# A change to a kernel

A Trainium2 kernel in raw Bass. Each change is traced through the code before it is run; then its result is given, and at the end why.

## The inputs

From the reference program:

~~~python
D_MODEL = 1024
BATCH = 1
SEQ = 512
DEPTH = 2
DEC_BATCH = 1
DEC_SEQ = 32
PAST_LEN = 256
CHUNK = 64
Q_BLOCK = 128
H_A = 4
D_A = D_MODEL // 16
DV_A = 2 * D_A
ATT_WIDTH = H_A * DV_A
H_M = 4
D_M = D_MODEL // 16
ML_WIDTH = H_M * D_M
CONV_CH = D_MODEL // 4
CONV_K = 3
MIX_WIDTH = ATT_WIDTH + ML_WIDTH + CONV_CH
H_X = 4
D_X = D_MODEL // H_X
N_MEM = 256
D_FF = -(-8 * D_MODEL // (3 * 256)) * 256
NUM_BUCKETS = 32
MAX_DISTANCE = 128
EPS = 1e-6
IN_WIDTHS = (H_A * 2 * D_A, H_A * 2 * D_A, H_A * DV_A, ML_WIDTH, ML_WIDTH, ML_WIDTH, ML_WIDTH, H_M, H_M, CONV_CH, CONV_CH, CONV_CH)
IN_COLS = sum(IN_WIDTHS)
kernel_name = 'hybrid_streaming_encoder_step'
~~~

The reference program's inputs, by name, type and shape:

~~~text
x_prompt: float32 [1, 512, 1024]
x_sample: float32 [1, 32, 1024]
mem_prompt: float32 [1, 256, 1024]
cache_att_k: float32 [2, 1, 256, 4, 128]
cache_att_v: float32 [2, 1, 256, 4, 128]
cache_mem_k: float32 [2, 1, 256, 4, 256]
cache_mem_v: float32 [2, 1, 256, 4, 256]
state_mlstm_C: float32 [2, 1, 4, 64, 64]
state_mlstm_n: float32 [2, 1, 4, 64]
state_mlstm_m: float32 [2, 1, 4]
state_conv: float32 [2, 1, 2, 256]
norm_mix: float32 [2, 1024]
w_in: float32 [2, 1024, 3336]
mlstm_gate_bias: float32 [2, 2, 4]
conv_w: float32 [2, 3, 256]
lambda_params: float32 [2, 4, 64]
norm_att_heads: float32 [2, 512]
norm_mlstm_heads: float32 [2, 256]
w_out: float32 [2, 1024, 1024]
norm_cross: float32 [2, 1024]
w_cq: float32 [2, 1024, 1024]
w_ck: float32 [2, 1024, 1024]
w_cv: float32 [2, 1024, 1024]
w_co: float32 [2, 1024, 1024]
norm_ffn: float32 [2, 1024]
w_gate: float32 [2, 1024, 2816]
w_up: float32 [2, 1024, 2816]
w_down: float32 [2, 2816, 1024]
rel_bias: float32 [32, 4]
norm_final: float32 [1024]
~~~

## The kernel

This version passes the check below. Parts that the changes do not touch are left out, as marked.

~~~python
import math
from contextlib import ExitStack
import concourse.bass as bass
import numpy as np
from concourse import mybir
F32 = mybir.dt.float32
F32R = mybir.dt.float32r
I32 = mybir.dt.int32
ALU = mybir.AluOpType
ACT = mybir.ActivationFunctionType
AX = mybir.AxisListType
P = 128
D = 1024
KT = D // P
SEQ, DEC, PAST, N_MEM = 512, 32, 256, 256
DEPTH = 2
T = SEQ + DEC
HALF = T // 2
HALVES = ((0, HALF), (HALF, T))
H_A, D_A, DV_A = 4, 64, 128
H_M, D_M, L_M = 4, 64, 64
NC_M = SEQ // L_M + 1
TM = NC_M * L_M
HC = H_M * NC_M
H_X, D_X = 4, 256
D_FF = 2816
FT = D_FF // P
HID = 8
N_FF = -(-FT // HID)
DOWN = [f"down{f}" for f in range(N_FF)]
EPS = 1e-6
MASKED = -1e30
NQ = SEQ // P
OFF = {}
# ... lines 35 to 39 left out
ML_FILL = [("qa", 1), ("ka", 1)]
ATT_FILL = [("va", 1), ("ck", 0), ("qa", 2), ("ka", 2), ("va", 2), ("qa", 3), ("ka", 3), ("va", 3),
            ("ck", 1), ("cv", 0), ("ck", 2), ("ck", 3), ("cv", 1)]
TAIL_FILL = [("ck", 4), ("ck", 5)]
CROSS_FILL = [[("cq", 2), ("cq", 3), ("cv", 2)], [("cq", 4), ("cq", 5), ("ck", 6), ("ck", 7)],
              [("cq", 6), ("cq", 7), ("cv", 3)]]
FINISHED = (4, 5, 0, 1, 2, 3)
KORD = (0, 1, 4, 5, 6, 7, 2, 3)
C_ID, C_BLK, C_MASK, C_SEL, C_CHUNK = 0, 128, 256, 320, 576
C_ALL = 584
HP = H_M * (NC_M - 1)
GATE_ROWS = (11, 9, 10)
N_IN, U_ST, LAM_C, GB, M_IN, N_PAR = 36, 38, 42, 44, 46, 50
RAW, LA = 3, 1
NHL = LA + 2
# ... lines 55 to 71 left out
def lay_bias(rel_bias):
    rel = np.arange(SEQ)[None, :] - np.arange(P)[:, None] - (SEQ - P)
    n = np.abs(rel)
    f = np.float32
    large = 8 + (np.log(np.maximum(n, 1).astype(f) / f(8)) / f(math.log(128 / 8)) * f(8)).astype(np.int32)
    bucket = np.where(rel > 0, 16, 0) + np.where(n < 8, n, np.minimum(large, 15))
    out = np.ascontiguousarray(rel_bias[bucket].transpose(0, 2, 1))
    out[0:64, :, SEQ - 64:SEQ] = MASKED
    return out
# ... lines 81 to 108 left out
        for n, (before, behind) in enumerate(phases):
# ... lines 110 to 127 left out
    rows = [("params", 0), ("rows_scan", 0), ("rows_scan", 1), ("rows_last", 0), ("rows_carry", 0), ("rows_turn", 0), ("lam", 0), None]
# ... lines 129 to 174 left out
    def residual(kind, m0=0):
        for m in range(m0, KT):
            steps.extend(tile(kind, m))
            if m and kind not in DOWN[:-1]:
                steps.append(("stat", (kind, m - 1)))
        if kind not in DOWN[:-1]:
            steps.append(("stat", (kind, KT - 1)))
# ... lines 182 to 205 left out
    for ph, part in zip(rest, (o0[0], o0[1], o1[0], o1[1], None, o0[2], None, o1[2], None)):
# ... lines 207 to 220 left out
def banks_of(kind, j):
    banks = {"norm_sum": (2,), "norm": (2, 3),
             "rows_last": (1,), "rows_carry": (2,), "rows_turn": (0,),
             "ml_score": (0, 1, 2, 3), "ml_turn": (0, 1, 2, 3), "ml_state": (0, 2), "ml_out": (1, 3),
             "a_turn": (0, 2), "a_score": (0, 1), "a_prob": (2,), "a_mix": (3,),
             "f_sum": (2,), "f_scale": (2, 3), "x_prob": (2,), "x_mix": (2, 3)}
    if kind == "x_score":
        return (job(j) % 2,)
    return banks.get(kind, ())
def job(j):
    return (NQ + 1) * j[0] + j[1]
class Plan:
    def __init__(self):
        self.units, self.tiles, self.early = [], [], set()
        self.steps = [build_layer(l, self.units, self.tiles, self.early) for l in range(DEPTH)]
        self.layer_units = [1 + max(u for m, _, _, u in self.tiles if m == l) for l in range(DEPTH)]
        self.tile_of = {(l, k, j): (n, u) for n, (l, k, j, u) in enumerate(self.tiles)}
        self.slot_freed, freed = [], [0, 0]
        for n, (_, kind, _, _) in enumerate(self.tiles):
            freed[n % 2] += 1 if kind == "ck" else 2
            self.slot_freed.append(freed[n % 2])
        self.fills, self.filled_before = {}, {}
        fills = [0] * 4
        for l in range(DEPTH):
            for kind, j in self.steps[l]:
                self.filled_before[l, kind, j] = list(fills)
                for b in banks_of(kind, j):
                    fills[b] += 1
                    self.fills[l, kind, j, b] = fills[b]
PLAN = Plan()
SUMS = [[step for step in steps if step[0] in ("norm_sum", "f_sum")] for steps in PLAN.steps]
OUTS = [("y_fm", (P, KT, T)), ("k_fm", (DEPTH, H_A, P, T)), ("mk_fm", (DEPTH, P, KT, N_MEM)),
# ... lines 253 to 258 left out
EVEN_ODD = ((0, D_M), (D_M, P))
def ml_blocks(b):
    return [(b, c) for c in range(NC_M - 1)] if b < 2 else [(0, NC_M - 1), (1, NC_M - 1)]
def att_shape(i):
    return (P, P * i, P * (i + 1)) if i < NQ else (DEC, SEQ, PAST + DEC)
def hybrid_streaming_encoder_step(nc, dram, out):
    ctx = ExitStack()
    with ctx:
        ctx.enter_context(nc.allow_non_contiguous_dma(reason="a few short rows of parameters and states"))
        def sb(name, shape, dt=F32):
            return ctx.enter_context(nc.sbuf_tensor(name, shape, dt))
        def sem(name):
            return ctx.enter_context(nc.semaphore(name))
# ... lines 272 to 279 left out
        bias = sb("bias", [P, H_A, SEQ])
        const = sb("const", [P, C_ALL])
        ones = sb("ones", [P, L_M])
        sq = sb("sq", [P, 2, T])
# ... lines 284 to 286 left out
        par = sb("par", [P, DEPTH, N_PAR])
        ident = const[:, C_ID:C_ID + P]
        blk_ones = const[:, C_BLK:C_BLK + P]
        lam_s = sb("lam_s", [P, 2])
        lam = sb("lam", [P, 2])
# ... lines 292 to 294 left out
        dec = sb("dec", [P, 8])
        gcol = sb("gcol", [P, 2, NC_M])
        wcol = sb("wcol", [L_M, HC])
        m36 = sb("m36", [HC, 1])
        s_max = sb("s_max", [P, 3, 2])
        s_neg = sb("s_neg", [P, 3, 2])
        s_sum = sb("s_sum", [P, 3, 2])
        s_rec = sb("s_rec", [P, 3, 2])
        x_max = sb("x_max", [P, 3])
        x_neg = sb("x_neg", [P, 3])
        x_sum = sb("x_sum", [P, 3])
        x_rec = sb("x_rec", [P, 3])
        one_t = sb("one_t", [P, 1])
        sel = sb("sel", [P, 2, P], F32R)
        base = (nc.sbuf_usable_end - nc.sbuf_bytes_remaining + 31) // 32 * 32
        size = (nc.sbuf_usable_end - base) // 32 * 8
        top = [0]
        def region(name, shape, dt=F32, at=None):
            words = int(np.prod(shape[1:]))
            if at is None:
                at = top[0]
                top[0] += (words + 7) // 8 * 8
            assert at + words <= size, (name, at + words, size)
            return nc.alloc_sbuf_tensor_at(name, shape, dt, offset=base + 4 * at)
        mkT = region("mkT", [P, KT, N_MEM])
        mv = region("mv", [P, 2, D])
# ... lines 321 to 335 left out
        kh = region("kh", [P, 2, T])
        vh = region("vh", [P, T])
        at_vtok = top[0]
        vtok_a = region("vtok_a", [P, 2, NQ + 1, P])
        past_v = region("past_v", [P, 2, 2, P])
        past_kT = region("past_kT", [P, 2, PAST])
        at_kst = top[0]
        top[0] += 128
        at_m = top[0]
        cbuf = region("cbuf", [P, T])
        ubuf = region("ubuf", [P, T + 4])
        ybuf = region("ybuf", [P, T + 4])
        u_st = region("u_st", [P, 2, 2])
        u_out = region("u_out", [P, 2, 2, 2])
        gst = region("gst", [H_M, 2, TM], at=at_vtok)
        rows = region("rows", [HC, 14, L_M])
        rown = region("rown", [1, 128], at=at_kst)
        gate_hi = region("gate_hi", [HP, 3, L_M], F32R)
        gate_lo = region("gate_lo", [HP, 3, L_M], F32R)
        diag = region("diag", [P, 3, NC_M - 1, L_M], F32R)
        w_ml = region("w_ml", [P, 8, L_M], at=3008)
        s_ml = region("s_ml", [P, 8, L_M], at=3520)
        v_ml = region("v_ml", [P, 8, L_M], at=0)
        k_ml = region("k_ml", [P, 8, L_M], at=512)
        q_ml = region("q_ml", [P, 8, L_M], at=1024)
        dn = region("dn", [P, 8, L_M], at=1536)
# ... lines 362 to 383 left out
        def bank(name):
            return ctx.enter_context(nc.psum_tensor(name, [P, 512], F32))
        proj = [[bank(f"proj{s}{h}") for h in range(2)] for s in range(2)]
        wk = [bank(f"work{b}") for b in range(4)]
        raw_in = [sem(f"raw_in{r}") for r in range(RAW)]
        split_hi, split_lo = sem("split_hi"), sem("split_lo")
        unit_done = sem("unit_done")
        slot_free = [sem(f"slot_free{s}") for s in range(2)]
        full = [sem(f"full{b}") for b in range(4)]
        free = [sem(f"free{b}") for b in range(4)]
        own_dve, own_act = sem("own_dve"), sem("own_act")
        p_g, p_c, p_par, p_set, p_bias, p_m = (sem(n) for n in ("p_g", "p_c", "p_par", "p_set", "p_bias", "p_m"))
        p_sq, p_add, p_xh, p_xl, p_mh = (sem(n) for n in ("p_sq", "p_add", "p_xh", "p_xl", "p_mh"))
        p_x = [sem(f"p_x{c}") for c in range(KT // 2)]
        y_done, e_out = sem("y_done"), sem("e_out")
        class Signals:
            def __init__(self, l):
                def s(name):
                    return sem(f"{name}_{l}")
                self.loads_in, self.rows_spread, self.root_ready = s("loads_in"), s("rows_spread"), s("root_ready")
                self.xn_hi_s, self.xn_lo_s = s("xn_hi_s"), s("xn_lo_s")
                self.xg_hi_s, self.xg_lo_s = s("xg_hi_s"), s("xg_lo_s")
                self.sq_ready, self.sq_added, self.head_sq = s("sq_ready"), s("sq_added"), s("head_sq")
                self.pads_set, self.o_sig, self.biased = s("pads_set"), s("o_sig"), s("biased")
                self.ls_in, self.ls_out = s("ls_in"), s("ls_out")
                self.scan_done, self.carry_done = s("scan_done"), s("carry_done")
                self.gate_in, self.gate_exp = s("gate_in"), s("gate_exp")
                self.diag_done, self.conv_done = s("diag_done"), s("conv_done")
                self.lam_sums, self.lam_exp = s("lam_sums"), s("lam_exp")
                self.ml_exp, self.ml_h = s("ml_exp"), s("ml_h")
                self.past_in = [s("past_in0"), s("past_in1")]
                self.a_neg, self.a_exp, self.a_ready = s("a_neg"), s("a_exp"), s("a_ready")
                self.xmem_in = [s("xmem_in0"), s("xmem_in1")]
                self.x_negd, self.x_ready, self.xo_hi_s = s("x_negd"), s("x_ready"), s("xo_hi_s")
                self.hid_in, self.g_act_s, self.hid_hi_s, self.hid_lo_s = s("hid_in"), s("g_act_s"), s("hid_hi_s"), s("hid_lo_s")
                self.k_stored, self.mk_stored, self.mv_stored = s("k_stored"), s("mk_stored"), s("mv_stored")
                self.v_stored = [s("v_stored0"), s("v_stored1")]
                self.m_stored, self.stored = s("m_stored"), s("stored")
        signals = [Signals(l) for l in range(DEPTH)]
        units, tiles = PLAN.units, PLAN.tiles
        def mixers_stored(e, l):
            e.wait_ge(signals[l].stored, 16 * 8)
            e.wait_ge(signals[l].k_stored, 16 * H_A)
            for r in range(2):
                e.wait_ge(signals[l].v_stored[r], 32 * (H_A // 2))
        def head_tile(k):
            return att_o[:, k, :] if k < H_A else mq[:, k - H_A, 0:T] if k < 6 else oc[:, k - 6, :]
        def next_operand(name, l):
            g = {"out": par[:, l, 8:16], "co": par[:, l, 16:24], DOWN[-1]: par[:, l, 0:8]}[name]
            return (g, xn_hi, xn_lo) if name == DOWN[-1] else (g, xg_hi, xg_lo)
        def stat_at(j):
            return KT * ("out", "co", DOWN[-1]).index(j[0]) + j[1]
        def memory_stored(e, l):
            e.wait_ge(signals[l].mk_stored, 16 * H_X)
            e.wait_ge(signals[l].mv_stored, 16)
        def wide(w):
            return w.rearrange("p k c -> p (k c)").rearrange("p (k c) -> p k c", c=2 * P)
        def token_sums(pe, bank, x, columns):
            n = columns.shape[-1]
            for t in range(NQ):
                nc.tensor.matmul(bank[:, n * t:n * t + n], x[:, P * t:P * t + P], columns, start=True, stop=True)
            return nc.tensor.matmul(bank[0:DEC, n * NQ:n * NQ + n], x[:, SEQ:T], columns, start=True, stop=True)
        def inverse_root(v, settle, n):
            x, w, r = ms[:, 0:n], ms_work[:, 0:n], root[:, 0:n]
            settle(v.tensor_scalar(r.bitcast(I32), x.bitcast(I32), -0.5, float(0x5F3759DF), ALU.mult, ALU.add))
            for step in range(3):
                settle(v.tensor_tensor(w, x, r, ALU.mult))
                settle(v.scalar_tensor_tensor(out=w, in0=w, scalar=-0.5, in1=r, op0=ALU.mult, op1=ALU.mult))
                last = v.scalar_tensor_tensor(out=r, in0=w, scalar=1.5, in1=r, op0=ALU.add, op1=ALU.mult)
                if step < 2:
                    settle(last)
            return last
        def tile_full(e, l, kind, j):
            e.wait_ge(unit_done, PLAN.tile_of[l, kind, j][1] + 1)
        def tile_read(e, l, kind, j):
            n = PLAN.tile_of[l, kind, j][0]
            e.wait_ge(slot_free[n % 2], PLAN.slot_freed[n])
        def bank_full(e, l, kind, j, b):
            e.wait_ge(full[b], PLAN.fills[l, kind, j, b])
        def bank_read(e, l, kind, j, b):
            e.wait_ge(free[b], PLAN.fills[l, kind, j, b])
        def banks_free(e, l, kind, j, banks=None):
            for b in banks_of(kind, j) if banks is None else banks:
                if PLAN.filled_before[l, kind, j][b]:
                    e.wait_ge(free[b], PLAN.filled_before[l, kind, j][b])
        with nc.Block() as block:
            @block.sync
            def _(sp):
                def load(dst, src, s):
                    sp.dma_start(dst, src).then_inc(s, 16)
# ... lines 474 to 484 left out
                for l in range(DEPTH):
                    S = signals[l]
                    def weights(n):
                        if n < len(units):
                            if n >= RAW:
                                sp.wait_ge(split_lo, n - RAW + 1)
                            load(raw[:, n % RAW], dram["weights"][n].rearrange("p (k c) -> p k c", c=P), raw_in[n % RAW])
                    def to(name):
                        return out[name][l:l + 1]
                    def load_past(h):
                        r = h % 2
                        load(past_kT[:, r], dram["past_kT"][l, h], S.past_in[r])
                        load(past_v[:, r], dram["past_v"][l, h], S.past_in[r])
                    def load_memory(h):
                        r = h % 2
                        load(xkT[:, r], dram["mem_kT"][l, h], S.xmem_in[r])
                        load(xv[:, r], dram["mem_v"][l, h], S.xmem_in[r])
                    for kind, j in PLAN.steps[l]:
# ... lines 503 to 570 left out
                        elif kind == "y":
                            sp.wait_ge(y_done, j + 1)
                            load(out["y_fm"][:, j, :], y[:, j, :], e_out)
                for S in signals:
                    sp.wait_ge(S.stored, 16 * 8)
                    sp.wait_ge(S.m_stored, 32)
                    sp.wait_ge(S.k_stored, 16 * H_A)
                    sp.wait_ge(S.mk_stored, 16 * H_X)
                    sp.wait_ge(S.mv_stored, 16)
                    for r in range(2):
                        sp.wait_ge(S.v_stored[r], 32 * (H_A // 2))
                sp.wait_ge(e_out, 16 * KT)
            @block.tensor
            def _(pe):
                mm, tp = nc.tensor.matmul, nc.tensor.transpose
                for l in range(DEPTH):
                    S = signals[l]
                    def operand(u, k):
# ... lines 589 to 604 left out
                        if kind == "gates":
                            if l:
                                pe.wait_ge(signals[l - 1].xg_lo_s, 2 * KT + kk + 1)
                            else:
                                pe.wait_ge(p_xl, kk + 1)
# ... lines 610 to 645 left out
                    for kind, j in PLAN.steps[l]:
# ... lines 647 to 650 left out
                        elif kind == "norm_sum":
                            if j:
                                pe.wait_ge(S.sq_added, (KT - 1) * j)
                            elif l:
                                pe.wait_ge(signals[l - 1].sq_added, (KT - 1) * 3)
                            else:
                                pe.wait_ge(p_set, 1)
                                pe.wait_ge(p_add, KT - 1)
                            token_sums(pe, wk[2], ssum, ones[:, 0:1]).then_inc(full[2], 1)
                        elif kind in ("norm", "f_scale"):
                            if (l, kind, j) == (0, "norm", 0):
                                pe.wait_ge(p_c, 16)
                            pe.wait_ge(S.root_ready, SUMS[l].index(("norm_sum" if kind == "norm" else "f_sum", j)) + 1)
                            heads = 2 if kind == "f_scale" and j >= H_A else 1
                            width = P // heads
                            for n in range(heads):
                                o = slice(width * n, width * n + width)
                                c = heads * NQ + n
                                last = mm(wk[2][o, 0:DEC], root[0:DEC, c:c + 1].broadcast_to([DEC, width]), ident[0:DEC, 0:DEC],
                                          start=True, stop=True)
                            last.then_inc(full[2], 1)
                            for n in range(heads):
                                o = slice(width * n, width * n + width)
                                for t in range(NQ):
                                    c = heads * t + n
                                    last = mm(wk[3][o, P * t:P * t + P], root[:, c:c + 1].broadcast_to([P, width]), ident,
                                              start=True, stop=True)
                            last.then_inc(full[3], 1)
                        elif kind == "rows_last":
                            pe.wait_ge(S.scan_done, 1)
                            mm(wk[1][0:1, 0:HC], rows[:, 3, 63:64], ident[0:HC, 0:HC], start=True, stop=True)
                            mm(wk[1][0:1, 64:64 + HC], rows[:, 6, 63:64], ident[0:HC, 0:HC], start=True, stop=True).then_inc(full[1], 1)
                        elif kind == "rows_carry":
                            pe.wait_ge(S.carry_done, 1)
                            mm(wk[2][0:HC, 0:1], rown[0:1, 0:HC], one_t[0:1, 0:1], start=True, stop=True).then_inc(full[2], 1)
                        elif kind == "rows_turn":
                            pe.wait_ge(S.gate_exp, 3)
                            tp(wk[0][0:L_M, 0:HC], rows[:, 4, :], ident[0:HC, 0:HC])
                            tp(wk[0][0:L_M, 64:64 + HC], rows[:, 12, :], ident[0:HC, 0:HC]).then_inc(full[0], 1)
                        elif kind == "ml_score":
                            blocks = ml_blocks(j)
                            w = L_M * len(blocks)
                            pe.wait_ge(S.diag_done, 7 if l else 8)
                            def spread(bank, q, more):
                                if j < 2:
                                    k = P if more else D_M
                                    return mm(bank[:, 0:w], sel[0:k, j, :], diag[0:k, q], start=True, stop=True)
                                for n in range(2):
                                    last = mm(bank[:, L_M * n:L_M * n + L_M], const[HP:HC, C_SEL + P * n:C_SEL + P * n + P],
                                              rows[HP:HC, GATE_ROWS[q], :], start=True, stop=not more)
                                    if more:
                                        last = mm(bank[:, L_M * n:L_M * n + L_M], ident, const[:, C_MASK:C_MASK + L_M],
                                                  start=False, stop=True)
                                return last
                            if j == 0:
                                pe.wait_ge(S.pads_set, 1)
                                for n in range(6):
                                    tile_read(pe, l, "ml", n)
                            spread(wk[0], 0, True).then_inc(full[0], 1)
                            spread(wk[3], 1, False).then_inc(full[3], 1)
                            for n, (hp, c) in enumerate(blocks):
                                cc = slice(L_M * c, L_M * c + L_M)
                                for a, b in EVEN_ODD:
# ... lines 714 to 716 left out
                        elif kind == "ml_turn":
                            blocks = ml_blocks(j)
                            per = len(blocks) // 2
                            for src, b0 in ((mvv, 0), (mk, 2)):
                                for n, (hp, c) in enumerate(blocks):
                                    if n % per == 0:
                                        banks_free(pe, l, kind, j, [b0 + n // per])
# ... lines 724 to 805 left out
                        elif kind == "f_sum":
                            pe.wait_ge(S.head_sq, FINISHED.index(j) + 1)
                            token_sums(pe, wk[2], sq[:, 0, :], ones[:, 0:1] if j < H_A else const[:, C_BLK:C_BLK + P:D_M]).then_inc(full[2], 1)
                        elif kind == "x_score":
                            (h, i), r = j, j[0] % 2
# ... lines 811 to 839 left out
            def _(act):
# ... lines 841 to 853 left out
                for l in range(DEPTH):
                    S = signals[l]
                    def settle(ins):
                        own[0] += 1
                        ins.then_inc(own_act, 1)
                        act.wait_ge(own_act, own[0])
                    def split(n):
                        if n < len(units):
                            act.wait_ge(raw_in[n % RAW], 16 * (n // RAW + 1))
                            if n >= NHL:
                                act.wait_ge(unit_done, n - NHL + 1)
                            u = units[n]
                            nt = u["nk"] * u["m"] // P
                            af(w_hi[:, n % NHL, 0:nt, :], raw[:, n % RAW, 0:nt, :], ACT.Copy).then_inc(split_hi, 1)
# ... lines 868 to 891 left out
                    for kind, j in PLAN.steps[l]:
# ... lines 893 to 929 left out
                        elif kind == "rows_carry":
                            act.wait_ge(S.gate_in, 1)
                            af(rows[:, 9, :], rows[:, 7, :], ACT.Exp, bias=m36[:], scale=-1.0).then_inc(S.gate_exp, 1)
                            af(rows[:, 10, :], rows[:, 8, :], ACT.Exp, scale=-1.0).then_inc(S.gate_exp, 1)
                            af(rows[:, 12, :], rows[:, 4, :], ACT.Exp, bias=rows[:, 11, 63:64]).then_inc(S.gate_exp, 1)
                        elif kind == "lam":
                            act.wait_ge(S.lam_sums, 1)
# ... lines 937 to 944 left out
                        elif kind == "ml_turn":
                            per = len(ml_blocks(j)) // 2
                            for b in range(2):
                                bank_full(act, l, kind, j, b)
                                src = wk[b][0:L_M, 0:P * per].rearrange("p (n e v) -> p n e v", e=2, v=D_M)
                                af(v_ml[0:D_M, per * b:per * b + per, :], src[:, :, 0, :], ACT.Copy)
                                af(v_ml[D_M:P, per * b:per * b + per, :], src[:, :, 1, :], ACT.Copy).then_inc(free[b], 1)
                        elif kind == "a_turn":
                            h, r = j, j % 2
                            if h >= 2:
                                act.wait_ge(S.v_stored[r], 32 * (h // 2))
                            bank_full(act, l, kind, j, 2)
                            af(vtok_a[0:DEC, r, NQ, :], wk[2][0:DEC, 0:P], ACT.Copy).then_inc(free[2], 1)
                        elif kind == "a_exp":
                            m, q0, nk = att_shape(j[1])
                            p2 = job(j) % 3
                            act.wait_ge(S.a_neg, job(j) + 1)
                            for c in range(2):
                                af(s_a[0:m, p2, c, 0:nk], s_a[0:m, p2, c, 0:nk], ACT.Exp, bias=s_neg[0:m, p2, c:c + 1],
                                   accum_out=s_sum[0:m, p2, c:c + 1]).then_inc(S.a_exp, 1)
                        elif kind == "a_prob":
                            (h, i) = j
                            m, q0, nk = att_shape(i)
                            if j == (0, 0):
                                act.wait_ge(S.stored, 16 * 8)
                            bank_full(act, l, kind, j, 2)
                            p2 = job(j) % 2
                            if i < NQ:
                                af(aT[:, p2, 0:nk], wk[2][:, 0:nk], ACT.Copy).then_inc(free[2], 1)
                            else:
                                af(aT[:, p2, 0:2 * DEC], wk[2][:, 0:2 * DEC], ACT.Copy)
                                af(aT[0:DEC, p2, 2 * DEC:3 * DEC], wk[2][0:DEC, 2 * DEC:3 * DEC], ACT.Copy).then_inc(free[2], 1)
                        elif kind == "a_mix":
                            (h, i) = j
                            m, q0, nk = att_shape(i)
                            bank_full(act, l, kind, j, 3)
                            af(att_o[:, h, q0:q0 + m], wk[3][:, 0:m], ACT.Copy).then_inc(free[3], 1)
# ... lines 982 to 1024 left out
            def _(dve):
# ... lines 1026 to 1029 left out
                for k in range(KT):
                    if k == 2:
                        dve.wait_ge(split_hi, 1)
                        v.tensor_tensor(w_lo[:, 0], raw[:, 0], w_hi[:, 0].bitcast(F32), ALU.subtract).then_inc(split_lo, 1)
                    dve.wait_ge(p_xh, k + 1)
                    v.scalar_tensor_tensor(out=xn_lo[:, k, :], in0=xT[:, k, :], scalar=g_first[:, k:k + 1],
                                           in1=xn_hi[:, k, :].bitcast(F32), op0=ALU.mult, op1=ALU.subtract).then_inc(p_xl, 1)
                    if k:
                        dve.wait_ge(p_sq, k + 1)
# ... lines 1039 to 1041 left out
                for l in range(DEPTH):
                    S = signals[l]
                    def settle(ins):
                        own[0] += 1
                        ins.then_inc(own_dve, 1)
                        dve.wait_ge(own_dve, own[0])
                    def split(n):
                        if n < len(units):
                            dve.wait_ge(split_hi, n + 1)
                            u, r, s = units[n], n % RAW, n % NHL
                            nt = u["nk"] * u["m"] // P
                            v.tensor_tensor(w_lo[:, s, 0:nt, :], raw[:, r, 0:nt, :],
                                            w_hi[:, s, 0:nt, :].bitcast(F32), ALU.subtract).then_inc(split_lo, 1)
                    def evacuate(n):
                        u = units[n]
# ... lines 1057 to 1059 left out
                        def scaled(dst, by=1.0, rows=slice(0, P)):
                            for h, (a, b) in enumerate(HALVES):
                                src = proj[s][h][rows, 0:HALF]
                                if by == 1.0:
                                    last = v.tensor_tensor(dst[:, a:b], src, rstd[rows, a:b], ALU.mult)
                                else:
                                    last = v.scalar_tensor_tensor(out=dst[:, a:b], in0=src, scalar=by, in1=rstd[rows, a:b],
                                                                  op0=ALU.mult, op1=ALU.mult)
                                last.then_inc(slot_free[s], 1)
                            return last
# ... lines 1070 to 1119 left out
                        elif kind == "b":
# ... lines 1121 to 1123 left out
                            v.tensor_tensor(oc[:, j, SEQ:T], ybuf[:, SEQ + 2:T + 2], proj[s][1][:, k:HALF], ALU.mult).then_inc(slot_free[s], 1)
                            v.tensor_copy(u_out[:, j, 1, :], ubuf[:, T + 2:T + 4]).then_inc(S.conv_done, 1)
                        elif kind in ("out", "co", *DOWN):
                            for h, (a, b) in enumerate(HALVES):
# ... lines 1128 to 1132 left out
                        elif kind == "up":
# ... lines 1134 to 1137 left out
                            dve.wait_ge(S.hid_hi_s, j + 1)
                            v.tensor_tensor(hid_lo[:, j % HID, :], hid[:, j % 2, :], hid_hi[:, j % HID, :].bitcast(F32), ALU.subtract).then_inc(S.hid_lo_s, 1)
                    def roots(kind, j, width, heads):
                        n = (NQ + 1) * heads
                        m = n - heads
                        v.tensor_scalar(ms[:, 0:m], wk[2][:, 0:m], 1.0 / width, EPS, ALU.mult, ALU.add)
                        v.tensor_scalar(ms[0:DEC, m:n], wk[2][0:DEC, m:n], 1.0 / width, EPS, ALU.mult, ALU.add).then_inc(free[2], 1)
                        bank_read(dve, l, kind, j, 2)
                        inverse_root(v, settle, n).then_inc(S.root_ready, 1)
                    def scan(path, op):
                        for n, (a, b) in enumerate(zip(path, path[1:])):
                            d = 1 << n
                            v.tensor_copy(rows[:, b, 0:d], rows[:, a, 0:d])
                            settle(v.tensor_tensor(rows[:, b, d:L_M], rows[:, a, d:L_M], rows[:, a, 0:L_M - d], op))
                    for kind, j in PLAN.steps[l]:
# ... lines 1153 to 1160 left out
                        elif kind == "pads":
# ... lines 1162 to 1165 left out
                            v.memset(mk[:, :, T:TM], 0.0)
                            v.memset(mvv[:, :, T:TM], 0.0).then_inc(S.pads_set, 1)
                        elif kind == "mem_split":
                            dve.wait_ge(p_mh, j + 1)
                            v.tensor_tensor(mem_lo[:, 2 * j:2 * j + 2, :], m_in[:, 2 * j:2 * j + 2, :],
                                            mem_hi[:, 2 * j:2 * j + 2, :].bitcast(F32), ALU.subtract)
                        elif kind == "y":
                            if j == 0:
                                dve.wait_ge(S.xg_hi_s, 3 * KT)
                            v.tensor_tensor(y[:, j, :], y[:, j, :], rstd[:], ALU.mult).then_inc(y_done, 1)
                        elif kind == "norm_sum":
                            bank_full(dve, l, kind, j, 2)
# ... lines 1178 to 1181 left out
                        elif kind == "stat":
                            (name, k), (g, hi, lo), q = j, next_operand(j[0], l), stat_at(j)
                            if j == ("out", 0):
                                mixers_stored(dve, l)
                            if k:
                                dve.wait_ge(S.sq_ready, q + 1)
                                if k >= 2:
                                    dve.wait_ge(S.sq_added, (KT - 1) * (q // KT) + k - 1)
                                v.tensor_tensor(ssum[:], ssum[:], sq[:, k % 2, :], ALU.add).then_inc(S.sq_added, 1)
                            if (l, name) == (DEPTH - 1, DOWN[-1]):
                                continue
                            dve.wait_ge(S.xg_hi_s, q + 1)
                            v.scalar_tensor_tensor(out=lo[:, k, :], in0=xT[:, k, :], scalar=g[:, k:k + 1], in1=hi[:, k, :].bitcast(F32),
                                                   op0=ALU.mult, op1=ALU.subtract).then_inc(S.xg_lo_s, 1)
                        elif (kind, j) == ("rows_scan", 0):
                            if l == 0:
                                dve.wait_ge(p_c, 16)
                                v.tensor_copy(sel[:], const[:, C_SEL:C_SEL + 2 * P].rearrange("p (j c) -> p j c", j=2)).then_inc(S.diag_done, 1)
                            v.tensor_copy(diag[D_M:P, 0], const[D_M:P, None, C_MASK:C_MASK + L_M].broadcast_to([D_M, NC_M - 1, L_M])).then_inc(S.diag_done, 1)
                            dve.wait_ge(S.rows_spread, 16 * 2 * H_M)
                            v.scalar_tensor_tensor(out=rows[:, 2, :], in0=rows[:, 1, :], scalar=-1.0, in1=rows[:, 1, :],
                                                   op0=ALU.mult, op1=ALU.min).then_inc(S.ls_in, 1)
                            dve.wait_ge(S.ls_out, 1)
                            settle(v.scalar_tensor_tensor(out=rows[:, 3, :], in0=rows[:, 1, :], scalar=0.0, in1=rows[:, 2, :],
                                                          op0=ALU.min, op1=ALU.subtract))
                            scan((3, 5, 3, 5, 3, 5, 3), ALU.add)
                        elif (kind, j) == ("rows_scan", 1):
                            settle(v.tensor_tensor(rows[:, 4, :], rows[:, 0, :], rows[:, 3, :], ALU.subtract))
                            scan((4, 5, 6, 5, 6, 5, 6), ALU.max)
                            v.memset(rown[:, 0:HC], 0.0).then_inc(S.scan_done, 1)
                        elif kind == "rows_last":
                            def at(o, c):
                                return rown[:, o + H_M * c:o + H_M * c + H_M]
                            dve.wait_ge(S.scan_done, 1)
                            bank_full(dve, l, kind, j, 1)
                            v.tensor_copy(at(0, NC_M - 1), par[0:1, l, M_IN:M_IN + H_M])
                            v.tensor_copy(rown[:, 36:72], wk[1][0:1, 0:HC])
                            v.tensor_copy(rown[:, 72:108], wk[1][0:1, 64:64 + HC]).then_inc(free[1], 1)
                            bank_read(dve, l, kind, j, 1)
                            for c in range(NC_M):
                                last = v.tensor_tensor(rown[:, 108:112], at(0, c), at(72, c), ALU.max)
                                settle(last)
                                dst = at(0, c + 1) if c < NC_M - 2 else rown[:, 120:124] if c == NC_M - 2 else rown[:, 124:128]
                                last = v.tensor_tensor(dst, rown[:, 108:112], at(36, c), ALU.add)
                                if c < NC_M - 1:
                                    settle(last)
                            last.then_inc(S.carry_done, 1)
                        elif kind == "rows_carry":
                            bank_full(dve, l, kind, j, 2)
                            v.tensor_copy(m36[:], wk[2][0:HC, 0:1]).then_inc(free[2], 1)
                            bank_read(dve, l, kind, j, 2)
                            settle(v.tensor_scalar(rows[:, 7, :], rows[:, 6, :], m36[:], None, ALU.max))
                            v.tensor_tensor(rows[:, 8, :], rows[:, 3, :], rows[:, 7, :], ALU.add)
                            v.tensor_scalar(rows[:, 11, :], rows[:, 7, :], -1.0, None, ALU.mult).then_inc(S.gate_in, 1)
                            dve.wait_ge(S.gate_in, 1)
                            dve.wait_ge(S.gate_exp, 3)
                            settle(v.tensor_scalar(rows[:, 10, :], rows[:, 10, :], 3e38, None, ALU.min))
                            settle(v.tensor_copy(gate_hi[:], rows[0:HP, 9:12, :]))
                            settle(v.tensor_tensor(gate_lo[:], rows[0:HP, 9:12, :], gate_hi[:].bitcast(F32), ALU.subtract))
                            own_chunk = const[0:HP, C_CHUNK:C_CHUNK + NC_M - 1, None].broadcast_to([HP, NC_M - 1, L_M])
                            for q, r in enumerate(GATE_ROWS):
                                for at_row, part in ((0, gate_hi), (HP, gate_lo)):
                                    v.tensor_tensor(diag[at_row:at_row + HP, q], part[:, r - 9:r - 8, :].bitcast(F32).broadcast_to([HP, NC_M - 1, L_M]),
                                                    own_chunk, ALU.mult).then_inc(S.diag_done, 1)
                        elif kind == "rows_turn":
                            bank_full(dve, l, kind, j, 0)
                            src = wk[0][0:L_M, 0:HC].rearrange("p (c hp e) -> p hp e c", e=2, c=NC_M)
                            v.tensor_copy(gcol[0:L_M], src[:, :, 0, :])
                            v.tensor_copy(gcol[L_M:P], src[:, :, 1, :])
                            v.tensor_copy(wcol[:], wk[0][0:L_M, 64:64 + HC]).then_inc(free[0], 1)
                            bank_read(dve, l, kind, j, 0)
                        elif kind == "lam":
                            dve.wait_ge(S.loads_in, 32)
                            v.tensor_tensor(lam_pr[:, 0:64], lam_in[:, 0:64], lam_in[:, 64:128], ALU.mult)
                            settle(v.tensor_tensor(lam_pr[:, 64:128], lam_in[:, 128:192], lam_in[:, 192:256], ALU.mult))
                            v.tensor_reduce(lam_s[:], lam_pr[:].rearrange("p (n d) -> p n d", n=2), AX.X, ALU.add).then_inc(S.lam_sums, 1)
                            dve.wait_ge(S.lam_exp, 1)
                            v.tensor_scalar(par[:, l, 24:28], par[:, l, 24:28], par[:, l, LAM_C + 1:LAM_C + 2], None, ALU.mult)
                            settle(v.scalar_tensor_tensor(out=lam[:, 0:1], in0=lam_s[:, 0:1], scalar=lam_s[:, 1:2], in1=par[:, l, LAM_C:LAM_C + 1],
                                                          op0=ALU.subtract, op1=ALU.add))
                            settle(v.tensor_scalar(lam[:, 1:2], lam[:, 0:1], -1.0, None, ALU.mult))
                        elif kind == "ml_score":
# ... lines 1264 to 1266 left out
                            bank_full(dve, l, kind, j, 0)
                            gc = gcol[:, j, 0:8, None] if j < 2 else gcol[:, :, NC_M - 1:NC_M]
                            v.tensor_tensor(w_ml[:, 0:w, :], ps[0], gc.broadcast_to([P, w, L_M]), ALU.add).then_inc(free[0], 1)
                            bank_full(dve, l, kind, j, 3)
                            q = mq[:, j, 0:SEQ].rearrange("p (n t) -> p n t", t=L_M) if j < 2 else mq[:, :, SEQ:TM]
# ... lines 1272 to 1276 left out
                        elif kind == "ml_turn":
                            per = len(ml_blocks(j)) // 2
                            wc = wcol[:].rearrange("p (c h) -> p h c", c=NC_M)
                            for n in range(2):
                                bank_full(dve, l, kind, j, 2 + n)
                                src = wk[2 + n][0:L_M, 0:P * per].rearrange("p (n e v) -> p n e v", e=2, v=D_M)
                                for e, (a, b) in enumerate(EVEN_ODD):
                                    wt = wc[:, 2 * j + e, per * n:per * n + per, None] if j < 2 else wc[:, 2 * n + e, NC_M - 1:NC_M, None]
                                    last = v.tensor_tensor(k_ml[a:b, per * n:per * n + per, :], src[:, :, e, :],
                                                           wt.broadcast_to([L_M, per, D_M]), ALU.mult)
                                last.then_inc(free[2 + n], 1)
                        elif kind == "ml_state":
# ... lines 1289 to 1291 left out
                            def update(n, before, after, final):
                                for x, bk, c in ((0, 0, slice(L_M * n, L_M * n + L_M)), (1, 2, slice(n, n + 1))):
                                    if before is None:
                                        last = v.tensor_copy(after[x], wk[bk][:, c])
                                    else:
                                        last = v.scalar_tensor_tensor(out=after[x], in0=before[x], scalar=dec[:, n:n + 1],
                                                                      in1=wk[bk][:, c], op0=ALU.mult, op1=ALU.add)
                                    if final:
                                        last.then_inc(free[bk], 1)
                                if not final:
                                    settle(last)
# ... lines 1303 to 1328 left out
                        elif kind == "a_turn":
                            h, r = j, j % 2
                            if h >= 2:
                                dve.wait_ge(S.v_stored[r], 32 * (h // 2))
                            bank_full(dve, l, kind, j, 0)
                            v.tensor_copy(vtok_a[:, r, 0:NQ, :], wk[0][:].rearrange("p (t d) -> p t d", t=NQ)).then_inc(free[0], 1)
                        elif kind == "a_score":
                            (h, i), n = j, job(j)
                            m, q0, nk = att_shape(i)
                            bs = bias[0:m, h, SEQ - nk:SEQ] if i < NQ else bias[0:m, h, P:P + nk]
                            p2 = n % 3
                            if n == 0:
                                dve.wait_ge(S.stored, 16 * 8)
                                dve.wait_ge(p_bias, 16)
                            if n >= 3:
                                bank_full(dve, l, "a_prob", divmod(n - 3, NQ + 1), 2)
                            for c in range(2):
                                bank_full(dve, l, kind, j, c)
                                v.tensor_tensor_reduce(s_a[0:m, p2, c, 0:nk], wk[c][0:m, 0:nk], bs, 1.0, -3e38,
                                                       ALU.add, ALU.max, s_max[0:m, p2, c:c + 1]).then_inc(free[c], 1)
                            for c in range(2):
                                bank_read(dve, l, kind, j, c)
                            v.tensor_scalar(s_neg[0:m, p2, :], s_max[0:m, p2, :], -1.0, None, ALU.mult).then_inc(S.a_neg, 1)
                        elif kind == "a_soft":
                            m, q0, nk = att_shape(j[1])
# ... lines 1354 to 1360 left out
                        elif kind == "f_sum":
                            bank_full(dve, l, kind, j, 2)
                            roots(kind, j, DV_A if j < H_A else D_M, 1 if j < H_A else 2)
                        elif kind == "f_scale":
                            g = par[:, l, 24 + j:25 + j]
# ... lines 1366 to 1369 left out
                        elif kind == "f_split":
                            dve.wait_ge(S.xn_hi_s, KORD.index(j) + 1)
                            v.tensor_tensor(xn_lo[:, j, :], head_tile(j), xn_hi[:, j, :].bitcast(F32), ALU.subtract).then_inc(S.xn_lo_s, 1)
                        elif kind == "x_score":
                            m, b, r = att_shape(j[1])[0], job(j) % 2, job(j) % 3
# ... lines 1375 to 1380 left out
                            settle(v.reciprocal(x_rec[0:m, r:r + 1], x_sum[0:m, r:r + 1]))
                            v.tensor_scalar(xp[0:m, r, :], xp[0:m, r, :], x_rec[0:m, r:r + 1], None, ALU.mult).then_inc(S.x_ready, 1)
                        elif kind == "x_mix":
                            k = 2 * j[0] + j[1]
                            dve.wait_ge(S.xo_hi_s, 2 * k + 1)
                            v.tensor_tensor(xn_lo[:, k, 0:SEQ], wk[3][:, 0:SEQ], xn_hi[:, k, 0:SEQ].bitcast(F32), ALU.subtract).then_inc(free[3], 1)
                            dve.wait_ge(S.xo_hi_s, 2 * k + 2)
                            v.tensor_tensor(xn_lo[:, k, SEQ:T], wk[2][:, 0:DEC], xn_hi[:, k, SEQ:T].bitcast(F32), ALU.subtract).then_inc(free[2], 1)
            @block.gpsimd
            def _(pool):
                nc.gpsimd.memset(one_t[:], 1.0)
                nc.gpsimd.memset(ones[:], 1.0).then_inc(p_set, 1)
def kernel(**inputs):
    import concourse.bacc as bacc
    from concourse.bass_utils import run_bass_kernel_spmd
    nc = bacc.Bacc("TRN2", target_bir_lowering=False, num_devices=1)
    consts, lam_consts = build_constants()
    given = {n: np.ascontiguousarray(a) for n, a in inputs.items()}
    def rows(a):
        return np.moveaxis(a.reshape(a.shape[:-1] + (-1, P)), -1, 0)
    sent = {"consts": consts}
    sent["x"] = np.ascontiguousarray(np.concatenate([given["x_prompt"][0], given["x_sample"][0]]).T.reshape(KT, P, T).transpose(1, 0, 2))
    sent["mem"] = np.ascontiguousarray(given["mem_prompt"][0].T.reshape(KT, P, N_MEM).transpose(1, 0, 2))
    sent["g_first"] = np.ascontiguousarray(rows(given["norm_mix"][0]))
    sent["bias"] = lay_bias(given["rel_bias"])
    packed = np.zeros((len(PLAN.units), P, KT * P), np.float32)
    for n, u in enumerate(PLAN.units):
        l = int(n >= PLAN.layer_units[0])
        w = given[u["w"]][l, P * u["r0"]:P * (u["r0"] + u["nk"])]
# ... lines 1410 to 1418 left out
    for at, a in ((0, g_next), (8, given["norm_cross"]), (16, given["norm_ffn"]), (24, given["norm_att_heads"]),
                  (28, given["norm_mlstm_heads"])):
# ... lines 1421 to 1428 left out
    sent["params"] = params
    sent["lam_in"] = np.ascontiguousarray(np.broadcast_to(given["lambda_params"].reshape(DEPTH, 1, 4 * D_A), (DEPTH, P, 4 * D_A)))
    sent["state_C"] = np.ascontiguousarray(given["state_mlstm_C"][:, 0].reshape(DEPTH, 2, P, D_M).transpose(0, 2, 1, 3))
    sent["past_kT"] = np.ascontiguousarray(given["cache_att_k"][:, 0].transpose(0, 2, 3, 1))
    sent["past_v"] = np.ascontiguousarray(given["cache_att_v"][:, 0].reshape(DEPTH, 2, P, H_A, DV_A).transpose(0, 3, 2, 1, 4))
# ... lines 1434 to 1436 left out
    for name, a in sent.items():
        arrays[f"in_{name}"] = a
        dram[name] = nc.dram_tensor(f"in_{name}", a.shape, mybir.dt.from_np(a.dtype), kind="ExternalInput").ap()
    for name, shape in OUTS:
        out[name] = nc.dram_tensor(f"out_{name}", shape, F32, kind="ExternalOutput").ap()
# ... lines 1442 to 1455 left out
~~~

## The check

Each version is built for the chip and then run in the instruction-level simulator with its race detector on. The run must end, and the outputs must be finite and agree with the reference within bounds. A version can fail by a data race, a semaphore race, a deadlock, NaN or inf, wrong values, a read of memory that it has not written, or a refusal by the build. The simulator fills memory that was never written with NaN and refuses most reads of bytes that still belong to an earlier tile.

## Change 1, to the kernel above

~~~diff
--- before.py
+++ after.py
@@ -305,6 +305,7 @@
         x_sum = sb("x_sum", [P, 3])
         x_rec = sb("x_rec", [P, 3])
         one_t = sb("one_t", [P, 1])
+        u_out = sb("u_out", [P, 2, 2, 2])
         sel = sb("sel", [P, 2, P], F32R)
         base = (nc.sbuf_usable_end - nc.sbuf_bytes_remaining + 31) // 32 * 32
         size = (nc.sbuf_usable_end - base) // 32 * 8
@@ -345,8 +346,6 @@
         cbuf = region("cbuf", [P, T])
         ubuf = region("ubuf", [P, T + 4])
         ybuf = region("ybuf", [P, T + 4])
-        u_st = region("u_st", [P, 2, 2])
-        u_out = region("u_out", [P, 2, 2, 2])
         gst = region("gst", [H_M, 2, TM], at=at_vtok)
         rows = region("rows", [HC, 14, L_M])
         rown = region("rown", [1, 128], at=at_kst)
@@ -395,7 +394,7 @@
         p_g, p_c, p_par, p_set, p_bias, p_m = (sem(n) for n in ("p_g", "p_c", "p_par", "p_set", "p_bias", "p_m"))
         p_sq, p_add, p_xh, p_xl, p_mh = (sem(n) for n in ("p_sq", "p_add", "p_xh", "p_xl", "p_mh"))
         p_x = [sem(f"p_x{c}") for c in range(KT // 2)]
-        y_done, e_out = sem("y_done"), sem("e_out")
+        y_done, e_out, sel_set = sem("y_done"), sem("e_out"), sem("sel_set")
         class Signals:
             def __init__(self, l):
                 def s(name):
@@ -407,7 +406,7 @@
                 self.pads_set, self.o_sig, self.biased = s("pads_set"), s("o_sig"), s("biased")
                 self.ls_in, self.ls_out = s("ls_in"), s("ls_out")
                 self.scan_done, self.carry_done = s("scan_done"), s("carry_done")
-                self.gate_in, self.gate_exp = s("gate_in"), s("gate_exp")
+                self.gate_in, self.gate_exp, self.gate_split = s("gate_in"), s("gate_exp"), s("gate_split")
                 self.diag_done, self.conv_done = s("diag_done"), s("conv_done")
                 self.lam_sums, self.lam_exp = s("lam_sums"), s("lam_exp")
                 self.ml_exp, self.ml_h = s("ml_exp"), s("ml_h")
@@ -690,7 +689,8 @@
                         elif kind == "ml_score":
                             blocks = ml_blocks(j)
                             w = L_M * len(blocks)
-                            pe.wait_ge(S.diag_done, 7 if l else 8)
+                            pe.wait_ge(sel_set, 1)
+                            pe.wait_ge(S.diag_done, 7)
                             def spread(bank, q, more):
                                 if j < 2:
                                     k = P if more else D_M
@@ -965,8 +965,6 @@
                         elif kind == "a_prob":
                             (h, i) = j
                             m, q0, nk = att_shape(i)
-                            if j == (0, 0):
-                                act.wait_ge(S.stored, 16 * 8)
                             bank_full(act, l, kind, j, 2)
                             p2 = job(j) % 2
                             if i < NQ:
@@ -1194,10 +1192,6 @@
                             v.scalar_tensor_tensor(out=lo[:, k, :], in0=xT[:, k, :], scalar=g[:, k:k + 1], in1=hi[:, k, :].bitcast(F32),
                                                    op0=ALU.mult, op1=ALU.subtract).then_inc(S.xg_lo_s, 1)
                         elif (kind, j) == ("rows_scan", 0):
-                            if l == 0:
-                                dve.wait_ge(p_c, 16)
-                                v.tensor_copy(sel[:], const[:, C_SEL:C_SEL + 2 * P].rearrange("p (j c) -> p j c", j=2)).then_inc(S.diag_done, 1)
-                            v.tensor_copy(diag[D_M:P, 0], const[D_M:P, None, C_MASK:C_MASK + L_M].broadcast_to([D_M, NC_M - 1, L_M])).then_inc(S.diag_done, 1)
                             dve.wait_ge(S.rows_spread, 16 * 2 * H_M)
                             v.scalar_tensor_tensor(out=rows[:, 2, :], in0=rows[:, 1, :], scalar=-1.0, in1=rows[:, 1, :],
                                                    op0=ALU.mult, op1=ALU.min).then_inc(S.ls_in, 1)
@@ -1237,12 +1231,7 @@
                             dve.wait_ge(S.gate_exp, 3)
                             settle(v.tensor_scalar(rows[:, 10, :], rows[:, 10, :], 3e38, None, ALU.min))
                             settle(v.tensor_copy(gate_hi[:], rows[0:HP, 9:12, :]))
-                            settle(v.tensor_tensor(gate_lo[:], rows[0:HP, 9:12, :], gate_hi[:].bitcast(F32), ALU.subtract))
-                            own_chunk = const[0:HP, C_CHUNK:C_CHUNK + NC_M - 1, None].broadcast_to([HP, NC_M - 1, L_M])
-                            for q, r in enumerate(GATE_ROWS):
-                                for at_row, part in ((0, gate_hi), (HP, gate_lo)):
-                                    v.tensor_tensor(diag[at_row:at_row + HP, q], part[:, r - 9:r - 8, :].bitcast(F32).broadcast_to([HP, NC_M - 1, L_M]),
-                                                    own_chunk, ALU.mult).then_inc(S.diag_done, 1)
+                            v.tensor_tensor(gate_lo[:], rows[0:HP, 9:12, :], gate_hi[:].bitcast(F32), ALU.subtract).then_inc(S.gate_split, 1)
                         elif kind == "rows_turn":
                             bank_full(dve, l, kind, j, 0)
                             src = wk[0][0:L_M, 0:HC].rearrange("p (c hp e) -> p hp e c", e=2, c=NC_M)
@@ -1338,7 +1327,6 @@
                             bs = bias[0:m, h, SEQ - nk:SEQ] if i < NQ else bias[0:m, h, P:P + nk]
                             p2 = n % 3
                             if n == 0:
-                                dve.wait_ge(S.stored, 16 * 8)
                                 dve.wait_ge(p_bias, 16)
                             if n >= 3:
                                 bank_full(dve, l, "a_prob", divmod(n - 3, NQ + 1), 2)
@@ -1390,6 +1378,21 @@
             def _(pool):
                 nc.gpsimd.memset(one_t[:], 1.0)
                 nc.gpsimd.memset(ones[:], 1.0).then_inc(p_set, 1)
+                pool.wait_ge(p_c, 16)
+                nc.gpsimd.tensor_copy(sel[:], const[:, C_SEL:C_SEL + 2 * P].rearrange("p (j c) -> p j c", j=2)).then_inc(sel_set, 1)
+                pool.wait_ge(sel_set, 1)
+                own_chunk = const[0:HP, C_CHUNK:C_CHUNK + NC_M - 1, None].broadcast_to([HP, NC_M - 1, L_M])
+                for l in range(DEPTH):
+                    S = signals[l]
+                    pool.wait_ge(S.pads_set, 1)
+                    nc.gpsimd.tensor_copy(diag[D_M:P, 0], const[D_M:P, None, C_MASK:C_MASK + L_M].broadcast_to([D_M, NC_M - 1, L_M])).then_inc(S.diag_done, 1)
+                    pool.wait_ge(S.gate_split, 1)
+                    for n, (q, part, at_row) in enumerate((q, part, at_row) for q in range(3) for part, at_row in ((gate_hi, 0), (gate_lo, HP))):
+                        r = GATE_ROWS[q] - 9
+                        pool.wait_ge(S.diag_done, 1 + n)
+                        nc.gpsimd.tensor_tensor(diag[at_row:at_row + HP, q], part[:, r:r + 1, :].bitcast(F32).broadcast_to([HP, NC_M - 1, L_M]),
+                                                own_chunk, ALU.mult).then_inc(S.diag_done, 1)
+                    pool.wait_ge(S.diag_done, 7)
 def kernel(**inputs):
     import concourse.bacc as bacc
     from concourse.bass_utils import run_bass_kernel_spmd
~~~

### Trace

1. The hunks in order.
 - `u_out` becomes an `sb` tensor before `sel`: 2·2·2 fp32, 32 bytes per partition.
 - Regions `u_st` and `u_out` go. `rows`, `gate_hi`, `gate_lo` and `diag` slide down 16 words.
 - New semaphore `sel_set`, and new per-layer `gate_split`.
 - PE `ml_score` waits `sel_set` 1 and `diag_done` 7 instead of `7 if l else 8`.
 - ACT `a_prob` (0,0) loses its `S.stored` wait.
 - DVE `rows_scan` 0 loses the `p_c` wait, the `sel` copy and the mask copy into `diag[D_M:P, 0]`.
 - DVE `rows_carry` loses six `diag` multiplies. The `gate_lo` subtract now increments `gate_split`.
 - DVE `a_score` n == 0 loses its `S.stored` wait and keeps `p_bias`.
 - Pool gains the `sel` copy, the mask copies and the multiplies for both layers.

2. `u_out`: written by `v.tensor_copy(u_out[:, j, 1, :], ...)` and read by stores on the sync queue (left out). The name is bound in the same function before the blocks, so hidden users find the new tensor. No printed line uses `u_st`. The convolution state has columns in `par` (`U_ST` = 38, four columns up to `LAM_C` = 42). Whether an unprinted line still names `u_st` is not visible, and nothing printed points to one.

3. Does the slide create an overlap? `mkT` takes 8·256 = 2048 words and `mv` 2·1024 = 2048. The fixed regions run `v_ml` 0–512, `k_ml` –1024, `q_ml` –1536, `dn` –2048, `w_ml` 3008–3520, `s_ml` 3520–4032. If the left-out lines do not reset `top`, these sit inside `mkT`/`mv` and below `at_m`. From `at_m` the sizes are `cbuf` 544, `ubuf` 548 padded to 552, `ybuf` 552, then `rows` at +1648 (before +1664), `gate_hi` +2544, `gate_lo` +2736, `diag` +2928 to +4464. `diag` uses automatic placement, so it cannot meet its neighbours. Space: the base grows by 8 words and the automatic top falls by 16. The full total cannot be formed.

4. Is `sel` ready for PE? Pool waits `p_c` 16, copies, and increments `sel_set`. PE waits `sel_set` 1. `sel` is written once and never again, and both layers meet the same single increment. Only Pool increments it. Closed.

5. `diag_done` by hand for one layer. Mask copy: 1. n = 0 waits 1 and writes `diag[0:32, 0]` from `gate_hi`, row 11−9 = 2; the count becomes 2. n = 1 waits 2 and writes `diag[32:64, 0]` from `gate_lo`; 3. n = 3 has q = 1, row 0, `gate_lo`; it waits 4 and makes 5. n = 5 has q = 2, row 1; it waits 6 and makes 7. Pool then waits 7, and PE waits 7. No other engine increments it now, so 7 has a single meaning in both layers. The old 8 in layer 0 was the `sel` copy, now counted separately. The Trainium skill's GPSIMD page warns that consecutive Pool instructions are not a barrier between cores; each multiply here waits for the previous increment, and its inputs come from DVE or from `const`.

6. Are the Pool operands legal? All are in SBUF and none in PSUM. `own_chunk` is 32 partitions, [32, 8, 64] with a zero step, reading `const` columns 576–584, exactly `C_ALL`. `part[:, r:r + 1, :]` broadcasts to [32, 8, 64], and the output `diag[at_row:at_row + 32, q]` is [32, 8, 64]. Starts are 0, 32 and 64, and two inputs of one multiply both start at 0. The output at 32 with inputs at 0 is a partition shift, as DVE had. The skill says of a GPSIMD `tensor_tensor` only that each core works on its native 16 partitions; it gives no rule that refuses a different output start. Outputs are F32R: `sel` is a copied selector, and `diag` multiplies already-rounded F32R parts by the chunk columns. The same products are formed as before, so the values should not shift.

7. Does Pool read finished gates? DVE settles the copy to `gate_hi`, then issues the subtract with `.then_inc(S.gate_split, 1)`. Pool waits 1, so both parts are complete. Losing the settle leaves no DVE reader of `gate_lo`. `own[0]` counts only issued settles, so later waits on `own_dve` still match. The decode `ml_score` reads `rows[HP:HC, 9..11]`: DVE waited `gate_in` and `gate_exp` 3 and settled row 10 before `gate_split`, and the chain through Pool to `diag_done` 7 carries that to PE.

8. The lost `p_c` wait on DVE: which DVE instruction still reads `const`? The printed ones were `sel`, the mask and `own_chunk`, all gone. PE waits `p_c` itself before the first `norm`. Pool waits it once, first.

9. Can Pool block? Layer 0 order: `p_c`, `sel`, `pads_set`, mask, `gate_split`, six multiplies. `pads_set` comes from the DVE `pads` step and `gate_split` from `rows_carry`; neither waits on `diag_done` in printed lines. PE `ml_score` already needed `pads_set` for j = 0. No cycle appears.

10. Does the mask copy start too early? In layer 1 it now hangs on `pads_set` instead of DVE's place at `rows_scan` 0. DVE reaches layer 1's `pads` only after its layer 0 steps, which include evacuating the last `down` tile behind `unit_done`. Hence PE's layer 0 reads, those of `diag` and of anything laid over it, are done when Pool starts. The lines of `pads` and its place within a layer (`build_layer`, `weave`) are left out. In layer 0, overlays used before `pads` cannot be listed.

11. Layer 1's `gate_hi` write against Pool's layer 0 reads: Pool finishes before `diag_done` 7, PE then fills banks 0 and 3, and DVE waits `bank_full` on them. Ordered. The same chain covers `s_a` or `aT` if they lie over `gate_hi`, `gate_lo` or `diag`.

12. The removed `stored` waits: what did they protect? `s_a` needs 3·2·512 = 3072 words if its rows are 512 wide, and its placement is left out. If it starts at `at_m`, it covers the old `u_out` at +1656. A store of `u_out` could then be read while DVE wrote `s_a`; with `u_out` moved, that hazard ends. Do the other stores behind 16·8 read bytes under `s_a` or `aT`? The m rows in `rown` have their own `m_stored` and sit below `at_m`; k and v have their own semaphores, and `a_turn` keeps its `v_stored` wait. The state buffers behind `after` in `ml_state` are in left-out lines, so no collision can be shown.

13. The removed ACT wait: ACT's first `aT` write follows `bank_full` of `a_prob`, which follows DVE's scores. It adds nothing beyond the store question of step 12.

14. Reuse of `u_out` in layer 1: DVE passes `mixers_stored(dve, l)` at stat ("out", 0) of layer 0, with `stored` 16·8, before layer 1's convolution writes. That wait remains.

15. Semaphores: about 36 global plus 2·47 = 130, under the 256 on the core, of which some are reserved.

16. Weighing. No printed line gives a certain fault. The riskiest new access is Pool's early mask write into `diag` in layer 1, closed by `v.memset(mvv[:, :, T:TM], 0.0).then_inc(S.pads_set, 1)` after DVE's layer 0 steps. The residual risk is a state store overlapped by attention scratch, a possible race, then a hidden use of `u_st`. The forecast is a pass.

Verdict before the run: it passes the check (chance of passing: 77 in 100).

### Result

The version passed the check. It also gave the right result on a Trainium2 chip.

## Why change 1 passed

A near version failed with a data race:

~~~text
RaceCondition: Serialization hazard (Pool instruction with Q7 core 4 reading SBUF partitions 64-79 then Pool instruction with Q7 core 0 reading SBUF partitions 64-79): the earlier instruction is Pool instruction #7 and engine Pool is only synchronized with Pool instructions through #4 when the current instruction issues; two Q7 cores both reading, or both writing, the same 16 SBUF partitions at the same time can corrupt data and hang the Pool engine (seen on trn2 hardware). Make the Pool engine wait for the earlier instruction's completion before it issues the current one.
Earlier instruction:
[cut]
~~~

From that version to this one:

~~~diff
--- before.py
+++ after.py
@@ -395,5 +395,5 @@
         p_sq, p_add, p_xh, p_xl, p_mh = (sem(n) for n in ("p_sq", "p_add", "p_xh", "p_xl", "p_mh"))
         p_x = [sem(f"p_x{c}") for c in range(KT // 2)]
-        y_done, e_out = sem("y_done"), sem("e_out")
+        y_done, e_out, sel_set = sem("y_done"), sem("e_out"), sem("sel_set")
         class Signals:
             def __init__(self, l):
@@ -690,5 +690,6 @@
                             blocks = ml_blocks(j)
                             w = L_M * len(blocks)
-                            pe.wait_ge(S.diag_done, 7 if l else 8)
+                            pe.wait_ge(sel_set, 1)
+                            pe.wait_ge(S.diag_done, 7)
                             def spread(bank, q, more):
                                 if j < 2:
@@ -1379,5 +1380,6 @@
                 nc.gpsimd.memset(ones[:], 1.0).then_inc(p_set, 1)
                 pool.wait_ge(p_c, 16)
-                nc.gpsimd.tensor_copy(sel[:], const[:, C_SEL:C_SEL + 2 * P].rearrange("p (j c) -> p j c", j=2)).then_inc(signals[0].diag_done, 1)
+                nc.gpsimd.tensor_copy(sel[:], const[:, C_SEL:C_SEL + 2 * P].rearrange("p (j c) -> p j c", j=2)).then_inc(sel_set, 1)
+                pool.wait_ge(sel_set, 1)
                 own_chunk = const[0:HP, C_CHUNK:C_CHUNK + NC_M - 1, None].broadcast_to([HP, NC_M - 1, L_M])
                 for l in range(DEPTH):
@@ -1386,8 +1388,10 @@
                     nc.gpsimd.tensor_copy(diag[D_M:P, 0], const[D_M:P, None, C_MASK:C_MASK + L_M].broadcast_to([D_M, NC_M - 1, L_M])).then_inc(S.diag_done, 1)
                     pool.wait_ge(S.gate_split, 1)
-                    for q, r in enumerate(GATE_ROWS):
-                        for at_row, part in ((0, gate_hi), (HP, gate_lo)):
-                            nc.gpsimd.tensor_tensor(diag[at_row:at_row + HP, q], part[:, r - 9:r - 8, :].bitcast(F32).broadcast_to([HP, NC_M - 1, L_M]),
-                                                    own_chunk, ALU.mult).then_inc(S.diag_done, 1)
+                    for n, (q, part, at_row) in enumerate((q, part, at_row) for q in range(3) for part, at_row in ((gate_hi, 0), (gate_lo, HP))):
+                        r = GATE_ROWS[q] - 9
+                        pool.wait_ge(S.diag_done, 1 + n)
+                        nc.gpsimd.tensor_tensor(diag[at_row:at_row + HP, q], part[:, r:r + 1, :].bitcast(F32).broadcast_to([HP, NC_M - 1, L_M]),
+                                                own_chunk, ALU.mult).then_inc(S.diag_done, 1)
+                    pool.wait_ge(S.diag_done, 7)
 def kernel(**inputs):
     import concourse.bacc as bacc
~~~

The change moves the `sel` copy, the mask copy and six `diag` multiplies to Pool, where program order does not hold back the eight Q7 cores. The place most easily broken is a Pool instruction whose operand starts at another partition than its predecessor's. Cores are counted from the operand's start, so in the mask copy on `diag[D_M:P, 0]` core 0 takes partitions 64–79, while in the full-height `sel` copy core 4 takes them.

The message states the rule: two Q7 cores both reading, or both writing, the same 16 partitions at once can corrupt data and hang Pool. Its pair, core 4 then core 0 reading 64–79, is the `sel` copy and the mask copy, both reading `const`: no other Pool instruction in the code reads partitions 64–79. In the near version that `sel` copy incremented `signals[0].diag_done`, and Pool waited on nothing of its own before the mask copy.

Here `pool.wait_ge(sel_set, 1)` orders that pair. `pool.wait_ge(S.diag_done, 1 + n)` orders each multiply after the previous Pool instruction, though the message's rule does not ask for it: from the mask copy to the last multiply, no 16 partitions are read, or written, by two different cores. `pool.wait_ge(S.diag_done, 7)` closes the layer before the next mask copy. Taking `sel` out of `diag_done` makes 1 to 7 mean the same in both layers.

The trace in hindsight. The forecast was right. Step 5's count holds: one mask copy and six multiplies give 7, and each multiply waits for the previous increment. It named that Pool instructions are no barrier, but only for data; two cores reading the same partitions was not considered. Step 4 treated `sel_set` only as PE's signal, missing that Pool's own wait on it orders the `sel` copy before the mask copy. Step 6 noted the shifted output start without drawing the core mapping.

Step 15 holds: 36 global semaphores with `sel_set`, and 47 per layer with `gate_split`, make 36 + 94 = 130, under the 256 on the core, of which some are reserved.

Steps 3, 10 and 12 rested on left-out lines; the pass settles under the checker the doubts about `u_st` and the removed `stored` waits.

To carry over. When work moves to Pool, check each pair of Pool instructions whose operands start at different partitions: count cores from each start, and look for a completion wait even where both only read.
